# A change to a kernel

A Trainium2 kernel in Tile. Each change is traced through the code before it is run; then its result is given, and at the end why.

## The inputs

From the reference program:

~~~python
D_MODEL = 1024
BATCH = 1
SEQ = 256
DEPTH = 2
GRID_W = 64
CTX_LEN = 256
ROPE_THETA = 10000.0
NORM_EPS = 1e-6
LB_FLOOR = 1e-30
Q_BLOCK = 128
CHUNK = 64
DA_HEADS = 4
DA_QK_DIM = 64
DA_V_DIM = 2 * DA_QK_DIM
HG_HEADS = 4
HG_K_DIM = 64
HG_V_DIM = 64
GD_HEADS = 4
GD_K_DIM = 64
GD_V_DIM = 64
GD_CONV = 3
FFN_CONV = 3
D_FF = 2816
DA_QK_W = DA_HEADS * 2 * DA_QK_DIM
DA_V_W = DA_HEADS * DA_V_DIM
HG_K_W = HG_HEADS * HG_K_DIM
HG_V_W = HG_HEADS * HG_V_DIM
GD_K_W = GD_HEADS * GD_K_DIM
GD_V_W = GD_HEADS * GD_V_DIM
MIX_W = DA_V_W + HG_V_W + GD_V_W
IN_SPLIT = (DA_QK_W, DA_QK_W, DA_V_W, HG_K_W, HG_V_W, 2 * HG_K_W, HG_V_W,
            2 * GD_K_W + GD_V_W, 2 * GD_HEADS, 2 * GD_HEADS, GD_V_W)
IN_COLS = sum(IN_SPLIT)
F32 = jnp.float32
kernel_name = "hybrid_diffattn_hgrn2_gdn_convffn_dit"
_drawn_inputs = setup_inputs
def setup_inputs(seed: int = 0) -> dict:
    key = jax.random.key(seed)
    ks = jax.random.split(key, 24)
    def nrm(k, shape, s):
        return jax.random.normal(k, shape, F32) * s
    dt = jnp.exp(jax.random.uniform(ks[15], (DEPTH, 2, GD_HEADS), F32, math.log(1e-3), math.log(1e-1)))
    return {
        'x': nrm(ks[0], (BATCH, SEQ, D_MODEL), 1.0),
        'c': nrm(ks[1], (BATCH, D_MODEL), 1.0),
        'ctx': nrm(ks[2], (BATCH, CTX_LEN, D_MODEL), 1.0),
        'c_ctx': nrm(ks[3], (D_MODEL,), 1.0),
        'ada_w': nrm(ks[4], (DEPTH, D_MODEL, 6 * D_MODEL), 0.5 * D_MODEL ** -0.5),
        'ada_b': nrm(ks[5], (DEPTH, 6 * D_MODEL), 0.01),
        'norm_g': 1.0 + nrm(ks[6], (DEPTH, 4, D_MODEL), 0.02),
        'w_in': nrm(ks[7], (DEPTH, D_MODEL, IN_COLS), D_MODEL ** -0.5),
        'w_out': nrm(ks[8], (DEPTH, MIX_W, D_MODEL), MIX_W ** -0.5),
        'da_lambda': nrm(ks[9], (DEPTH, 4, DA_QK_DIM), 0.1),
        'da_subln_g': 1.0 + nrm(ks[10], (DEPTH, DA_V_DIM), 0.02),
        'hg_lb_logits': nrm(ks[11], (DEPTH, 2, HG_K_W), 0.1),
        'hg_norm_g': 1.0 + nrm(ks[12], (DEPTH, HG_V_DIM), 0.02),
        'gd_conv_w': nrm(ks[13], (DEPTH, GD_CONV, 2 * GD_K_W + GD_V_W), GD_CONV ** -0.5),
        'gd_a_log': jnp.log(jax.random.uniform(ks[14], (DEPTH, 2, GD_HEADS), F32, 1.0, 16.0)),
        'gd_dt_bias': dt + jnp.log(-jnp.expm1(-dt)),
        'gd_norm_g': 1.0 + nrm(ks[16], (DEPTH, GD_V_DIM), 0.02),
        'ffn_w_up': nrm(ks[17], (DEPTH, D_MODEL, 2 * D_FF), D_MODEL ** -0.5),
        'ffn_conv_w': nrm(ks[18], (DEPTH, FFN_CONV, 2 * D_FF), FFN_CONV ** -0.5),
        'ffn_conv_b': nrm(ks[19], (DEPTH, 2 * D_FF), 0.01),
        'ffn_w_down': nrm(ks[20], (DEPTH, D_FF, D_MODEL), D_FF ** -0.5),
    }
def setup_inputs(seed=0):
    import zlib
    import numpy as np
    out = dict(_drawn_inputs(seed))
    spreads = {}
    factors = {'norm_g': 2.873,
     'da_lambda': 4.228,
     'da_subln_g': 8.0,
     'hg_lb_logits': 8.0,
     'hg_norm_g': 8.0,
     'gd_norm_g': 8.0,
     'ffn_conv_b': 8.0}
    for name, (base, spread) in spreads.items():
        noise = np.random.default_rng([zlib.crc32(name.encode()), seed]).standard_normal(out[name].shape)
        drawn = base * np.exp(spread * noise) if base else spread * noise
        out[name] = jnp.asarray(drawn.astype(out[name].dtype))
    for name, factor in factors.items():
        out[name] = (out[name] * factor).astype(out[name].dtype)
    return out
~~~

## The kernel

This version passes the check below. Parts that the changes do not touch are left out, as marked.

~~~python
import itertools
import math
from contextlib import ExitStack
import numpy as np
import concourse.bacc as bacc
import concourse.bass as bass
import concourse.tile as tile
from concourse import mybir
from concourse.bass_utils import run_bass_kernel_spmd
F32 = mybir.dt.float32
F32R = mybir.dt.float32r
U32 = mybir.dt.uint32
AF = mybir.ActivationFunctionType
ALU = mybir.AluOpType
AX = mybir.AxisListType
PSUM = bass.MemoryType.PSUM
P = 128
D = 1024
KT = 8
DEPTH = 2
NCTX = 256
NTOK = 512
DFF = 2816
GROUPS = [(0, 8), (8, 8), (16, 6)]
EPS = 1e-6
LEVELS = 6
SPLIT = 4
POOL_LO = 3
R2, RAW, WHI, WLO = 16, 4, 3, 2
UPS, HEAD = 6, 6
RATE = 110, 110, 40, 70, 28, 24
GD_Q, GD_K, GD_V, GD_G = 0, 2, 4, 6
HG_Q, HG_G, HG_F, HG_I = 8, 10, 12, 16
DA_K, DA_V, DA_Q = 18, 22, 26
N_IN = 30
def in_columns():
    base = np.cumsum([0, 512, 512, 512, 256, 256, 512, 256, 768, 8, 8, 256])
    daq, dak, dav, hgq, hgi, hgf, hgg, gdq, ga, gb, gdg = base[:11].tolist()
    starts = [gdq + 128 * i for i in range(6)] + [gdg, gdg + 128]
    starts += [hgq, hgq + 128, hgg, hgg + 128]
    starts += [hgf + 128 * i for i in range(4)] + [hgi, hgi + 128]
    starts += [dak + 128 * i for i in range(4)]
    starts += [dav + 128 * i for i in range(4)]
    starts += [daq + 128 * i for i in range(4)]
    ab = []
    for h2 in range(2):
        for kind in (ga, gb):
            for d in range(2):
                for hp in range(2):
                    ab.append(kind + d * 4 + hp * 2 + h2)
    return starts, ab
V_OFF = {}
_n = 0
for _name, _w in (("g", 32), ("adab", 48), ("subln", 1), ("lbl", 4), ("hgn", 1), ("gdn", 1),
                  ("cw", 18), ("fw", 132), ("fb", 44), ("alog", 4), ("dt", 4)):
    V_OFF[_name] = (_n, _w)
    _n += _w
V_N = _n
C_OFF = {}
# ... lines 60 to 65 left out
C_N = _n
def constants():
    c = np.zeros((P, C_N), np.float32)
    def put(name, a):
        o, w = C_OFF[name]
        c[:, o:o + w] = a
# ... lines 72 to 74 left out
    same = (i[:, None] // 64) == (i[None] // 64)
# ... lines 76 to 92 left out
    for lev in range(LEVELS):
        b = 1 << lev
        sib = (r // (2 * b)) == (j // (2 * b))
        rl, jl = (r // b) % 2 == 0, (j // b) % 2 == 0
        hg.append(sib & (rl != jl))
    put("hgm", np.concatenate(hg, 1))
    n_freq = 16
# ... lines 100 to 107 left out
TABLES = {"le": "natural_log_exp_and_others", "silu": "silu_and_others", "sig": "sigmoid_and_others"}
def order_of(d):
    return list(range(8)) if d == 0 else [3, 2, 1, 0, 7, 6, 5, 4]
class Kernel:
    def __init__(self, ctx, tc, I, out, dbg=None):
        self.tc, self.nc, self.I, self.out, self.dbg = tc, tc.nc, I, out, dbg
        self.table, self.table_ins, self.members, self.prev_members = None, None, [], []
        E = ctx.enter_context
        self.cp = E(tc.tile_pool(name="cp", bufs=1))
        self.pool = E(tc.tile_pool(name="pool", bufs=1))
        self.ps = {n: E(tc.tile_pool(name=f"ps{n}", bufs=b, space=PSUM)) for n, b in (("d", 2), ("a", 2), ("g", 2), ("h", 2))}
        self.BUFS = {"h": 8, "g": 5, "fk": 4, "qk": 5, "kq": 2, "r2": R2, "d2": 3, "g2": 3, "h2": 4, "hv": 2, "raw": RAW, "whi": WHI, "wlo": WLO}
        self.uid = 0
        self.ring = itertools.cycle(["g"] * 5 + ["kq"] * 2 + ["fk"] * 4)
        self.memo, self.mod = {}, {}
    def nm(self, s):
        self.uid += 1
        return f"{s}_{self.uid}"
    def pg(self, tag, name, dtype=F32):
        return self.pool.tile([P, 1024], dtype, tag=tag, bufs=self.BUFS[tag], name=self.nm(name))
    def tmp(self, tag, name):
        return self.pool.tile([P, 512], F32, tag=tag, bufs=self.BUFS[tag], name=self.nm(name))
    def alt(self, n):
        return self.nc.gpsimd if n % POOL_LO == 1 else self.nc.vector
    def halves(self, tag, name):
        t = self.pg(tag, name)
        return [t[:, :512], t[:, 512:]]
    def small(self, tag, w, bufs=2):
        return self.pool.tile([P, w], F32, tag=f"s{tag}", bufs=bufs, name=self.nm("s" + tag))
    def bank(self, p, name):
        return self.ps[p].tile([P, 512], F32, tag="b", name=self.nm(name))
    def dump(self, name, ap):
        if self.dbg is not None and name in self.dbg:
            self.nc.sync.dma_start(self.dbg[name], ap)
    def _dep(self, ins, names):
        x = getattr(ins, "ins", ins)
        for n in names:
            self.tc.add_manual_dep(
                x, n, mybir.DependencyInfo(mybir.DependencyClass.NoSync, mybir.DependencyReason.DATA), reason="table order")
        return x.name
    def tables(self, want):
        if self.table == want:
            return
        ins = self.nc.scalar.preload_act_table_set(TABLES[want])
        names = list(self.members)
        if self.table_ins is not None:
            names.append(self.table_ins)
        self.table_ins = self._dep(ins, names)
        self.members = []
        self.table = want
    def act(self, out, in_, func, scale=1.0, bias=None, accum_out=None):
        want = {AF.Exp: "le", AF.Ln: "le", AF.Silu: "silu", AF.Sigmoid: "sig"}.get(func)
        kw = {}
        if bias is not None:
            kw["bias"] = bias
        if accum_out is not None:
            kw["accum_out"] = accum_out
        if want is not None:
            self.tables(want)
        ins = self.nc.scalar.activation(out, in_, func, scale=scale, **kw)
        if want is not None:
            self.members.append(self._dep(ins, [self.table_ins]))
        return ins
    def load_consts(self):
        nc = self.nc
        self.c = self.cp.tile([P, C_N], F32, name="consts")
        self.v = [self.cp.tile([P, V_N], F32, name=f"vec{l}") for l in range(DEPTH)]
        self.cT = self.cp.tile([P, KT, 2], F32, name="cT")
        self.cs = self.cp.tile([P, KT, 32], F32, name="cs")
        nc.sync.dma_start(self.cT, self.I["cT"])
        nc.sync.dma_start(self.c, self.I["consts"])
        nc.sync.dma_start(self.v[0], self.I["vec"][0])
        self.load_x(0)
        nc.vector.memset(self.cs, 0.0)
        self.act(self.cs[:, :, 0:2], self.cT, AF.Silu)
    def load_x(self, ly):
        self.x = []
        for k in range(KT):
            t = self.tmp("r2", "x")
            if ly == 0:
                self.nc.sync.dma_start(t, self.I["xT"][:, k, :])
            else:
                self.nc.sync.dma_start(t[:, NCTX:], self.xs[:, k, :])
            self.x.append(t)
    def C(self, name, a=0, b=None):
        o, w = C_OFF[name]
        return self.c[:, o + a:o + (w if b is None else b)]
    def V(self, ly, name, a=0, b=None):
        o, w = V_OFF[name]
        return self.v[ly][:, o + a:o + (w if b is None else b)]
    def load_raw(self, src, cols):
        raw = self.pg("raw", "raw")
        self.nc.sync.dma_start(raw[:, :cols], src)
        return raw
    def wload(self, src, kg=8, m=128, eng=None):
        nc = self.nc
        cols = kg * m
        raw = self.load_raw(src, cols)
        hi = self.pg("whi", "whi", F32R)
        lo = self.pg("wlo", "wlo", F32R)
        nc.scalar.copy(hi[:, :cols], raw[:, :cols])
        (eng or nc.vector).tensor_sub(lo[:, :cols], raw[:, :cols], hi[:, :cols].bitcast(F32))
        view = lambda t: t[:, :cols].rearrange("p (k m) -> p k m", m=m)
        return view(hi), view(lo)
    def dense(self, ps, w, acts, lo, hi, start=True, stop=True):
        nc = self.nc
        wh, wl = w
        n = len(acts)
        for k in range(n):
            ah, al = acts[k][:, 0, lo:hi], acts[k][:, 1, lo:hi]
            nc.tensor.matmul(ps, wh[:, k, :], ah, start=start and k == 0, stop=False)
            nc.tensor.matmul(ps, wl[:, k, :], ah, start=False, stop=False)
            nc.tensor.matmul(ps, wh[:, k, :], al, start=False, stop=stop and k == n - 1)
    def dense_gen(self, ps, w, acts, lo, hi):
        nc = self.nc
        wh, wl = w
        n = len(acts)
        for k in range(n):
            ah, al = acts[k][:, 0, lo:hi], acts[k][:, 1, lo:hi]
            nc.tensor.matmul(ps, wh[:, k, :], ah, start=k == 0, stop=False)
            nc.tensor.matmul(ps, wl[:, k, :], ah, start=False, stop=False)
            nc.tensor.matmul(ps, wh[:, k, :], al, start=False, stop=k == n - 1)
            if k % 3 == 2:
                yield
    def split_act(self, page, src, lo, hi, eng="v"):
        self.nc.scalar.copy(page[:, 0, lo:hi], src)
        e = self.nc.vector if eng == "v" else self.nc.gpsimd
        e.tensor_sub(page[:, 1, lo:hi], src, page[:, 0, lo:hi].bitcast(F32))
    def act_page(self, tag, name):
        return self.pg(tag, name, F32R).rearrange("p (s t) -> p s t", s=2)
    def ada(self, ly, blocks):
        nc = self.nc
        if ly not in self.mod:
            self.mod[ly] = self.cp.tile([P, 48, 2], F32, name=f"mod{ly}")
        mod = self.mod[ly]
        for j in blocks:
            ps = self.bank("d", "ada")
            for kc in range(4):
                w = self.load_raw(self.I["ada_w"][ly, j, kc], 1024).rearrange("p (k n) -> p k n", k=2)
                for kk in range(2):
                    k = 2 * kc + kk
                    g = k % 4
                    nc.tensor.matmul(ps[32 * g:32 * g + 32, :], self.cs[:, k, :], w[:, kk, :], start=k < 4, stop=k >= 4,
                                     tile_position=(0, 32 * g))
            st = self.tmp("d2", "adas")
            nc.vector.tensor_copy(st, ps)
            ps2 = self.bank("d", "ada2")
            for i in range(4):
                nc.tensor.transpose(ps2[:, 128 * i:128 * i + 128], st[:, i * 128:(i + 1) * 128], self.C("ident"))
            sm = self.small("adr", 8)
            nc.vector.reduce_sum(sm, ps2.rearrange("p (a g s) -> p a s g", a=4, g=4)[:, :, 0:2, :], axis=AX.X)
            nc.vector.tensor_tensor(
                mod[:, 4 * j:4 * j + 4, :], sm.rearrange("p (a s) -> p a s", s=2),
                self.V(ly, "adab", 4 * j, 4 * j + 4).unsqueeze(2).to_broadcast([P, 4, 2]), ALU.add)
    def ada_col(self, ly, piece, k, s):
        return self.mod[ly][:, piece * 8 + k, s:s + 1]
    def ada_scale(self, ly, which, half):
        key = "sc", ly, which, half
        if key not in self.memo:
            t = self.cp.tile([P, 4, 2], F32, name=f"sc{ly}_{which}_{half}")
            c = 8 * (1 if which == 0 else 4) + 4 * half
            g = self.V(ly, "g", 16 * which + 4 * half, 16 * which + 4 * half + 4).unsqueeze(2).to_broadcast([P, 4, 2])
            self.nc.vector.scalar_tensor_tensor(t, self.mod[ly][:, c:c + 4, :], 1.0, g, ALU.add, ALU.mult)
            self.memo[key] = t
        return self.memo[key]
    def ada_gate(self, ly, which):
        if ("gt", ly, which) not in self.memo:
            t = self.cp.tile([P, 8, 2], F32, name=f"gt{ly}_{which}")
            piece = 2 if which == 0 else 5
            g = self.V(ly, "g", 16 * which + 8, 16 * which + 16).unsqueeze(2).to_broadcast([P, 8, 2])
            self.nc.vector.tensor_tensor(t, self.mod[ly][:, piece * 8:piece * 8 + 8, :], g, ALU.mult)
            self.memo["gt", ly, which] = t
        return self.memo["gt", ly, which]
    def streams(self, lo):
        return [(s, 256 * s, 256 * s + 256) for s in range(2) if 256 * s >= lo]
    def sumsq_begin(self):
        return self.bank("a", "ss")
    def sumsq_add(self, ps, k, src, a, b):
        sq = self.tmp("g2", "sq")
        self.nc.scalar.activation(sq[:, a:b], src, AF.Square)
        g = k % 4
        self.nc.tensor.matmul(ps[32 * g:32 * g + 32, a:b], self.C("ones", 0, 32), sq[:, a:b], start=k < 4, stop=k >= 4,
                              tile_position=(0, 32 * g))
    def sumsq_end(self, ps, a, b):
        nc = self.nc
        s1 = self.tmp("h2", "ss1")
        nc.vector.tensor_copy(s1[:, a:b], ps[:, a:b])
        ps2 = self.bank("a", "ss2")
        nc.tensor.matmul(ps2[:, a:b], self.C("ones"), s1[:, a:b], start=True, stop=True)
        r = self.tmp("h2", "rstd")
        self.act(s1[:, a:b], ps2[:, a:b], AF.Ln, scale=1.0 / (32 * D), bias=self.C("eps"))
        self.act(r[:, a:b], s1[:, a:b], AF.Exp, scale=-0.5)
        return r
    def norm_x(self, a, b):
        ps = self.sumsq_begin()
        for k in range(KT):
            self.sumsq_add(ps, k, self.x[k][:, a:b], a, b)
        r = self.sumsq_end(ps, a, b)
        return r
    def norm_mod(self, ly, which, pages, k, r, a, b):
        nc = self.nc
        A = self.ada_scale(ly, which, k // 4)
        t = self.tmp("d2", "xn")
        for s, c, d in self.streams(a):
            if c < b:
                B = self.ada_col(ly, 0 if which == 0 else 3, k, s)
                nc.vector.scalar_tensor_tensor(t[:, c:d], self.x[k][:, c:d], A[:, k % 4, s:s + 1], r[:, c:d], ALU.mult, ALU.mult)
                hi, lo = pages[k][:, 0, c:d], pages[k][:, 1, c:d]
                nc.scalar.activation(hi, t[:, c:d], AF.Identity, bias=B)
                nc.vector.scalar_tensor_tensor(lo, t[:, c:d], B, hi.bitcast(F32), ALU.add, ALU.subtract)
    def norm_all(self, ly, which, pages, a, b):
        r = self.norm_x(a, b)
        for k in range(KT):
            self.norm_mod(ly, which, pages, k, r, a, b)
            yield
    def new_pages(self):
        return [self.act_page("h", "h") for k in range(KT)]
    def residual(self, ly, which, ys, ss, s, a, b):
        nc = self.nc
        r = self.sumsq_end(ss, a, b)
        G = self.ada_gate(ly, which)
        for k in range(KT):
            t = self.tmp("d2", "rs")
            e = nc.gpsimd if k % 2 else nc.vector
            e.tensor_mul(t[:, a:b], ys[k][:, a:b], r[:, a:b])
            nc.vector.scalar_tensor_tensor(self.x[k][:, a:b], t[:, a:b], G[:, k, s:s + 1], self.x[k][:, a:b], ALU.mult, ALU.add)
            yield
    def conv3(self, dst, ps, w3, bias):
        nc = self.nc
        n = dst.shape[1] // 256
        if bias is None:
            nc.scalar.activation(dst, ps, AF.Copy, scale=w3[1])
        else:
            nc.scalar.activation(dst, ps, AF.Identity, scale=w3[1], bias=bias)
        dv = dst.rearrange("p (s t) -> p s t", s=n)
        pv = ps.rearrange("p (s t) -> p s t", s=n)
        nc.vector.scalar_tensor_tensor(dv[:, :, 1:], pv[:, :, :255], w3[0], dv[:, :, 1:], ALU.mult, ALU.add)
        nc.vector.scalar_tensor_tensor(dv[:, :, :255], pv[:, :, 1:], w3[2], dv[:, :, :255], ALU.mult, ALU.add)
    def proj_copy(self, ly, idx, hT, lo, dst):
        w = self.wload(self.I["w_in"][ly, idx], 8, 128)
        ps = self.bank("d", "in")
        yield from self.dense_gen(ps[:, lo:], w, hT, lo, NTOK)
        self.evac(idx, dst[:, lo:], ps[:, lo:])
        yield
    def evac(self, idx, dst, src):
        if idx % 2:
            self.nc.scalar.copy(dst, src)
        else:
            self.nc.vector.tensor_copy(dst, src)
    def proj_part(self, ly, idx, hT, a, b, dst, bank="d"):
        w = self.wload(self.I["w_in"][ly, idx], 8, 128, self.alt(idx) if b - a == 256 else None)
        ps = self.bank(bank, "in")
        yield from self.dense_gen(ps[:, a:b], w, hT, a, b)
        if idx < GD_G:
            self.conv3(dst[:, a:b], ps[:, a:b], [self.V(ly, "cw", 3 * idx + j, 3 * idx + j + 1) for j in range(3)], None)
        else:
            self.evac(idx, dst[:, a:b], ps[:, a:b])
        yield
    def head_end(self, o, gcol, gate, inv_n, ones, lo, p, tag, mtag):
        nc = self.nc
        sq = self.tmp(tag, "fsq")
        nc.scalar.activation(sq[:, lo:], o[:, lo:], AF.Square)
        ps2 = self.bank(p, "fin")
        nc.tensor.matmul(ps2[:, lo:], ones, sq[:, lo:], start=True, stop=True)
        self.act(sq[:, lo:], ps2[:, lo:], AF.Ln, scale=inv_n, bias=self.C("eps"))
        self.act(sq[:, lo:], sq[:, lo:], AF.Exp, scale=-0.5)
        nc.vector.scalar_tensor_tensor(o[:, lo:], o[:, lo:], gcol, sq[:, lo:], ALU.mult, ALU.mult)
        if gate is not None:
            nc.vector.tensor_mul(o[:, lo:], o[:, lo:], gate[:, lo:])
        page = self.act_page(mtag, "mix")
        self.split_act(page, o[:, lo:], lo, NTOK, "g")
        return page
    def bmm(self, pv, L, R, items):
        for n, c in enumerate(items):
            l, r = L(c), R(c)
            for h in (0, 64):
                self.nc.tensor.matmul(pv[h:h + 64, n], l[h:h + 64], r[h:h + 64], start=True, stop=True)
    def relay(self, p, dst, srcs):
        nc = self.nc
        ps = self.bank(p, "rel")
# ... lines 388 to 394 left out
        for h in range(2):
            for q in range(2):
# ... lines 397 to 399 left out
                else:
                    nc.vector.tensor_copy(o, i)
    def gdn_gates(self, ly, ab):
        nc = self.nc
        ps = self.bank("g", "abt")
        pv = ps[:, 0:64].rearrange("p (c j) -> p c j", j=8)
        for c in range(8):
            for h2 in range(2):
                nc.tensor.matmul(pv[64 * h2:64 * h2 + 64, c, :], ab[0:16, 64 * c:64 * c + 64], self.C("ident", 8 * h2, 8 * h2 + 8)[0:16],
                                 start=True, stop=True)
        a = self.small("a", 32)
        beta = self.small("beta", 32)
        v5 = lambda t: t.rearrange("p (hp hf s c) -> p hp hf s c", hp=2, hf=2, s=2)
        for hp in range(2):
            for d in range(2):
                j = d * 2 + hp
                src = lambda j: pv[:, :, j].rearrange("p (hf c) -> p hf c", hf=2)
                nc.vector.tensor_scalar(v5(a)[:, hp, :, 1 - d, :], src(j), self.V(ly, "dt", j, j + 1), None, ALU.add)
                nc.vector.tensor_copy(v5(beta)[:, hp, :, 1 - d, :], src(4 + j))
        self.act(beta, beta, AF.Exp, scale=-1.0)
        nc.vector.tensor_scalar(beta, beta, 1.0, None, ALU.add)
# ... lines 421 to 434 left out
        ps = self.bank("g", "gc")
        pg = ps[:, 0:64]
        lv = la.rearrange("p (q s c) -> p q s c", s=2, c=4)
        for s in range(2):
            po = pg[:, 16 * s:16 * s + 16].rearrange("p (q c) -> p q c", c=4)
            for h in (0, 64):
                nc.tensor.matmul(po[h:h + 64], self.C("inc2", 64 * s, 64 * s + 64)[h:h + 64], lv[h:h + 64, :, s, :], start=True, stop=True)
        nc.tensor.matmul(pg[:, 32:64], self.C("bones"), la, start=True, stop=True)
        gc = self.small("gc", 32)
        nc.vector.tensor_copy(gc.rearrange("p (q s c) -> p s q c", s=2, c=4), pg[:, 0:32].rearrange("p (s q c) -> p s q c", s=2, c=4))
        kd = self.small("kd", 32)
        nc.vector.tensor_tensor(kd, pg[:, 32:64], gc, ALU.subtract)
        nc.vector.tensor_scalar(kd, kd, 0.0, None, ALU.min)
        self.act(kd, kd, AF.Exp)
        be = self.small("be", 32)
# ... lines 450 to 452 left out
    def gdn(self, ly, hp, G, kq, v, last, res):
# ... lines 454 to 468 left out
        for hf in range(2):
# ... lines 470 to 496 left out
            N = X[:, 0:256]
# ... lines 498 to 522 left out
                def joint(c0, c1, bit0):
                    ap = MT[:, 256 * bit0 + 64 * c0:256 * bit0 + 64 * c0 + 1]
                    return bass.AP(tensor=ap.tensor, offset=ap.offset,
                                   ap=[list(ap.ap[0]), [2 * b, (c1 - c0) * 32 // b], [b + (256 if bit0 == 0 else -256), 2], [1, b]])
# ... lines 527 to 549 left out
            U, wT, kt, Sst = X, pC[:, 512:1024], bk, MT
            def scaled(dst, src, n):
                nc.gpsimd.tensor_tensor(s4(dst), two(src), sel(n).rearrange("p (s c) -> p s c", s=2).unsqueeze(3).to_broadcast([P, 2, 4, 64]), ALU.mult)
            scaled(bk, ktok, "be")
# ... lines 554 to 564 left out
            def pair(t, i):
                ap = t[:, 64 * (3 - i):64 * (3 - i) + 1]
                return bass.AP(tensor=ap.tensor, offset=ap.offset, ap=[list(ap.ap[0]), [64 + 128 * i, 2], [1, 64]])
# ... lines 568 to 609 left out
    def hgrn_lb(self):
        nc = self.nc
        l = [self.V(i, "lbl") for i in range(DEPTH)]
        m, e0, e1, s, r = (self.small(f"lb{i}", 4, 1) for i in range(5))
        nc.vector.tensor_tensor(m, l[0], l[1], ALU.max)
        nc.vector.tensor_sub(e0, l[0], m)
        nc.vector.tensor_sub(e1, l[1], m)
        self.act(e0, e0, AF.Exp)
        self.act(e1, e1, AF.Exp)
        nc.vector.tensor_add(s, e0, e1)
        nc.vector.reciprocal(r, s)
        nc.vector.tensor_mul(e0, e0, r)
        nc.vector.tensor_mul(e1, e1, r)
        self.lbs = []
        for ly in range(DEPTH):
            lb = self.cp.tile([P, 4], F32, name=f"lb{ly}")
            om = self.cp.tile([P, 4], F32, name=f"om{ly}")
            fl = self.cp.tile([P, 4], F32, name=f"fl{ly}")
            if ly == 0:
                nc.vector.tensor_sub(lb, e0, e0)
            else:
                nc.vector.tensor_add(lb, e0, e1)
                nc.vector.tensor_sub(lb, lb, e0)
            nc.vector.tensor_scalar(om, lb, -1.0, 1.0, ALU.mult, ALU.add)
            nc.vector.tensor_scalar(fl, lb, 1e-30, None, ALU.max)
            self.lbs.append((om, fl))
# ... lines 636 to 651 left out
    def hgrn(self, ly, hp, FK, hi, q, gate, last, res):
        nc = self.nc
        w0 = 4 if last else 0
        lo = 64 * w0
# ... lines 656 to 678 left out
        def scores(kk, qq):
            ps = self.bank("h", "hs")
            self.bmm(wk(ps)[:, w0:], kk, qq, range(w0, 8))
            return ps
        ps = scores(lambda w: kd[:, 64 * w:64 * w + 64], lambda w: q[:, 64 * w:64 * w + 64])
        nc.scalar.copy(Stot[:, lo:], ps[:, lo:])
        yield
        for lev in range(LEVELS):
            b = 1 << lev
            nb = 512 // b
            def joint(t, a, e):
                ap = t[:, 0, a:e]
                return bass.AP(tensor=ap.tensor, offset=ap.offset,
                               ap=[list(ap.ap[0]), [2 * b, (e - a) // (2 * b)], [512 + b, 2], [1, b]])
# ... lines 693 to 697 left out
            T = Tl[lev]
            def tot(a, first):
                s0, i0, step = (0, 2 * (a // (2 * b)) + 1, nb - 1) if first else (1, 2 * (a // (2 * b)) + 1, -nb - 1)
                ap = T[:, s0, i0:i0 + 1]
                return bass.AP(tensor=ap.tensor, offset=ap.offset,
                               ap=[list(ap.ap[0]), [2, (NTOK - a) // (2 * b)], [step, 2], [0, b]])
# ... lines 704 to 740 left out
    def da_lambda(self, ly):
        nc = self.nc
        lam_init = 0.8 - 0.6 * math.exp(-0.3 * ly)
        lt = self.tmp("d2", "lam")
        nc.sync.dma_start(lt[:, :256], self.I["lam"][ly])
        l = lt[:, :256].rearrange("p (a b d) -> p a b d", a=2, b=2)
        pr = lt[:, 256:384].rearrange("p (a d) -> p a d", a=2)
# ... lines 748 to 751 left out
        nl = self.cp.tile([P, 1], F32, name=f"nlam{ly}")
        nc.vector.tensor_sub(nl, s[:, 1:2], s[:, 0:1])
        nc.vector.tensor_scalar(nl, nl, -lam_init, None, ALU.add)
        gs = self.cp.tile([P, 1], F32, name=f"subg{ly}")
        nc.vector.tensor_scalar(gs, self.V(ly, "subln"), 1.0 - lam_init, None, ALU.mult)
        return nl, gs
    def da_values(self, dv):
        ps = self.bank("a", "vt")
        for tt in range(4):
            self.nc.tensor.transpose(ps[:, 128 * tt:128 * tt + 128], dv[:, 128 * tt:128 * tt + 128], self.C("ident"))
        vt = self.pool.tile([P, 512], F32, tag="vt", bufs=2, name=self.nm("vt"))
        self.nc.scalar.copy(vt, ps)
        return vt
    def rope(self, t):
        nc = self.nc
        t = t[:, NCTX:]
        ps = self.bank("a", "rope")
        nc.tensor.matmul(ps[:, :256], self.C("perm"), t, start=True, stop=True)
        r = self.tmp("d2", "rope")[:, :256]
        nc.vector.tensor_tensor(r, ps[:, :256], self.C("sin"), ALU.mult)
        nc.vector.tensor_tensor(t, t, self.C("cos"), ALU.mult)
        nc.vector.tensor_tensor(t, t, r, ALU.add)
    def da(self, ly, h, q, k, vt, nl, gs, last, res):
        nc = self.nc
        lo = NCTX if last else 0
        o = self.tmp("r2", "do")
        for s, a, b in self.streams(lo):
            nk = 2 if s == 0 else 4
            wts = []
            for qt in range(2):
                e, rc = [], []
                for m in range(2):
                    ps = self.bank("a", "sc")
                    nc.tensor.matmul(ps[:, :128 * nk], q[64 * m:64 * m + 64, a + 128 * qt:a + 128 * qt + 128],
                                     k[64 * m:64 * m + 64, :128 * nk], start=True, stop=True)
                    mx = self.small("mx", 1, 4)
                    nc.vector.reduce_max(mx, ps[:, :128 * nk], axis=AX.X)
# ... lines 789 to 792 left out
                    nc.vector.reciprocal(sm, sm)
                    e.append(em)
                    rc.append(sm)
                nc.vector.tensor_tensor(rc[1], rc[1], nl, ALU.mult)
                nc.vector.tensor_scalar(e[0], e[0], rc[0], None, ALU.mult)
# ... lines 798 to 803 left out
                nc.scalar.copy(wt[:, :128 * nk], pt[:, :128 * nk])
                wts.append(wt)
                yield
            po = self.bank("a", "do")
# ... lines 808 to 812 left out
            yield
        res[h] = self.head_end(o, gs, None, 1.0 / 128, self.C("ones"), lo, "a", "r2", "qk")
        yield
    def weave(self, *lists, until=None):
        gens = [[g, n, 0.0] for g, n in lists]
        stop = lists[until][0] if until is not None else None
        while gens:
            x = min(gens, key=lambda x: x[2])
            try:
                next(x[0])
                x[2] += 1.0 / x[1]
            except StopIteration:
                gens.remove(x)
                if x[0] is stop:
                    return
    def mixers(self, ly, hT, last, pending):
        nc = self.nc
        qlo = NCTX if last else 0
        ab = self.tmp("r2", "ab")
        kq = [self.pg("kq", "kq").rearrange("p (s t) -> p s t", s=2) for hp in range(2)]
        gv = [self.tmp("r2", "gv") for hp in range(2)]
        gg, hg, hq = [[None] * 2 for i in range(3)]
        hf = [None] * 4
        R = {}
        tiles = []
        for hp in range(2):
            tiles += [(GD_K + hp, kq[hp][:, 0, :]), (GD_Q + hp, kq[hp][:, 1, :]), (GD_V + hp, gv[hp])]
        late = [(base + i, (l, i)) for base, l, n in ((HG_F, hf, 4), (HG_Q, hq, 2), (HG_G, hg, 2), (GD_G, gg, 2)) for i in range(n)]
        banks = iter("aahh" if ly == 0 else "")
        def part(idx, dst, a, b, bank="d"):
            if a >= qlo or idx // 2 not in (GD_Q // 2, GD_G // 2, HG_Q // 2, HG_G // 2):
                if isinstance(dst, tuple):
                    l, i = dst
                    if l[i] is None:
                        l[i] = self.tmp("r2", "raw")
                    dst = l[i]
                yield from self.proj_part(ly, idx, hT, a, b, dst, bank)
        def head(a, b, more):
            w = self.wload(self.I["w_ab"][ly], 8, 16)
            ps = self.bank("g", "ab")
            self.dense(ps[0:16, a:b], w, hT, a, b)
            nc.vector.tensor_copy(ab[0:16, a:b], ps[0:16, a:b])
            yield
            for n, (idx, dst) in enumerate(tiles + more):
                yield from part(idx, dst, a, b, "d" if n < 2 else next(banks, "d"))
        def tail():
            for n, (idx, dst) in enumerate(late):
                yield from part(idx, dst, NCTX if last and n < 4 else qlo if n >= 4 else 0, NTOK)
        if last:
            self.weave((head(0, NCTX, late[:4]), HEAD * 3), (pending, 16))
            self.weave((head(NCTX, NTOK, []), 1))
        else:
            self.weave((head(0, NTOK, []), 1))
        for idx, dst in tiles:
            l = qlo if idx // 2 == GD_Q // 2 else 0
            self.act(dst[:, l:], dst[:, l:], AF.Silu)
        G = self.gdn_gates(ly, ab)
        nl, gs = self.da_lambda(ly)
        mix = {}
        def gd():
            for hp in range(2):
                go = {}
                yield from self.gdn(ly, hp, G, kq[hp], gv[hp], last, go)
                mix[6 + hp] = self.head_end(go[hp], self.V(ly, "gdn"), gg[hp], 1.0 / 64, self.C("bones"), qlo, "g", "r2", "g")
                yield
        gd = gd()
        self.weave((tail(), 30), (gd, RATE[5]), until=0)
        for t in hq + hg + gg:
            self.act(t[:, qlo:], t[:, qlo:], AF.Silu)
        FK = self.hgrn_gates(ly, hf)
        vts = {}
        def in_proj():
            seq = [("hi", HG_I, i, 0) for i in range(2)]
            for i in range(4):
                seq += [("dk", DA_K, i, 0), ("dv", DA_V, i, 0), ("dq", DA_Q, i, qlo)]
            for n, base, i, lo in seq:
                if n == "dk":
                    page = self.pg("qk", "qk")
                t = {"dk": lambda: page[:, :512], "dq": lambda: page[:, 512:]}.get(n, lambda: self.tmp("r2", "raw"))()
                yield from self.proj_copy(ly, base + i, hT, lo, t)
                if n in ("dk", "dq"):
                    self.rope(t)
                elif n == "dv":
                    vts[i] = self.da_values(t)
                R[n, i] = t
            R["done"] = True
        def hgr(hp):
            while "done" not in R:
                yield
            yield from self.hgrn(ly, hp, FK[hp], R["hi", hp], hq[hp], hg[hp], last, mix)
        def att():
            for h in range(4):
                while ("dq", h) not in R:
                    yield
                yield from self.da(ly, h, R["dq", h], R["dk", h], vts[h], nl, gs, last, mix)
        gens = [(in_proj(), RATE[0]), (gd, RATE[1]), (hgr(0), RATE[2]), (hgr(1), RATE[2] - 1), (att(), RATE[3])]
        if ly == 0:
            gens.append((self.ada_gen([(0, j) for j in range(4, 12)] + [(1, j) for j in range(12)]), RATE[4]))
        self.weave(*gens)
        return [mix[i] for i in range(8)]
    def ada_gen(self, blocks):
        for ly, j in blocks:
            self.ada(ly, [j])
            yield
    def out_proj(self, ly, mix, ss, a, b):
        for m in range(KT):
            w = self.wload(self.I["w_out"][ly, m], eng=self.alt(m))
            ps = self.bank("d", "op")
            self.dense(ps[:, a:b], w, mix, a, b)
            self.nc.vector.tensor_copy(self.ys[m][:, a:b], ps[:, a:b])
            self.sumsq_add(ss, m, ps[:, a:b], a, b)
            yield
    def sub_end(self, ly, which, ss, s, a, b, pages):
        yield from self.residual(ly, which, self.ys, ss, s, a, b)
        if pages is not None:
            yield from self.norm_all(ly + which, 1 - which, pages, a, b)
    def sub_layer(self, ly, which, lo, work, pages):
        chain = None
        for s, a, b in self.streams(lo):
            ss = self.sumsq_begin()
            gens = [(work(ss, a, b), KT)]
            if chain is not None:
                gens.append((chain, 16))
            self.weave(*gens)
            chain = self.sub_end(ly, which, ss, s, a, b, pages)
        return chain
    def ffn_up(self, ly, f, half, hT, a, b, u):
        ft = half * 22 + f
        w = self.wload(self.I["w_up"][ly, ft], eng=self.alt(half) if b - a == 256 else None)
        ps = self.bank("d", "up")
        self.dense(ps[:, a:b], w, hT, a, b)
        self.conv3(u[:, a:b], ps[:, a:b], [self.V(ly, "fw", 3 * ft + j, 3 * ft + j + 1) for j in range(3)],
                   self.V(ly, "fb", ft, ft + 1))
    def ffn_gate(self, us, lo):
        self.act(us[0][:, lo:], us[0][:, lo:], AF.Silu)
        self.nc.gpsimd.tensor_mul(us[0][:, lo:], us[0][:, lo:], us[1][:, lo:])
        page = self.act_page(next(self.ring), "gT")
        self.split_act(page, us[0][:, lo:], lo, NTOK, "g")
        return page
    def ffn(self, ly, hT, lo, pending):
        nc = self.nc
        ys = None
        if lo:
            self.weave((pending, 1))
        for gi, (f0, fn) in enumerate(GROUPS):
            gT = []
            f = f0
            if gi == 0 and lo == 0:
                us = [self.halves("qk", "u") for i in range(SPLIT)]
                def part(a, b):
                    for i in range(SPLIT):
                        for half in range(2):
                            self.ffn_up(ly, i, half, hT, a, b, us[i][half])
                            yield
                self.weave((part(0, NCTX), UPS), (pending, 16))
                self.weave((part(NCTX, NTOK), 1))
                gT = [self.ffn_gate(u, lo) for u in us]
                f = SPLIT
            for f in range(f, f0 + fn):
                us = self.halves("qk", "u")
                for half in range(2):
                    self.ffn_up(ly, f, half, hT, lo, NTOK, us[half])
                gT.append(self.ffn_gate(us, lo))
            if ys is None:
                ys = self.ys = [self.tmp("r2", "yf") for m in range(KT)]
            def down(ss, a, b):
                for m in range(KT):
                    w = self.wload(self.I[f"w_down{gi}"][ly, m], fn, eng=self.alt(m) if b - a == 256 else None)
                    ps = self.bank("d", "dn")
                    self.dense(ps[:, a:b], w, gT, a, b)
                    if gi == 0:
                        nc.vector.tensor_copy(ys[m][:, a:b], ps[:, a:b])
                    else:
                        nc.vector.tensor_tensor(ys[m][:, a:b], ys[m][:, a:b], ps[:, a:b], ALU.add)
                    if ss is not None:
                        self.sumsq_add(ss, m, ys[m][:, a:b], a, b)
                    yield
            if gi < len(GROUPS) - 1:
                self.weave((down(None, lo, NTOK), 1))
            else:
                pages = self.new_pages() if ly == 0 else None
                return pages, self.sub_layer(ly, 1, lo, down, pages)
    def run(self):
        nc = self.nc
        self.xs = nc.dram_tensor("x_spill", (P, KT, 256), F32, kind="Internal").ap()
        self.load_consts()
        r = self.norm_x(0, NTOK)
        hT = self.new_pages()
        for h in range(2):
            self.ada(0, [h, h + 2])
            for k in range(4 * h, 4 * h + 4):
                self.norm_mod(0, 0, hT, k, r, 0, NTOK)
        nc.sync.dma_start(self.v[1], self.I["vec"][1])
        self.hgrn_lb()
        pending = None
        for ly in range(DEPTH):
            last = ly == DEPTH - 1
            lo = NCTX if last else 0
            if ly:
                pending = self.spill(pending)
            mix = self.mixers(ly, hT, last, pending)
            self.load_x(ly)
            for i, p in enumerate(mix):
                self.dump(f"mix{i}_{ly}", p.bitcast(F32))
            hT = self.new_pages()
            self.ys = [self.tmp("r2", "y") for m in range(KT)]
            pending = self.sub_layer(ly, 0, lo, lambda ss, a, b: self.out_proj(ly, mix, ss, a, b), hT)
            hT, pending = self.ffn(ly, hT, lo, pending)
        for k, _ in enumerate(pending):
            nc.sync.dma_start(self.out[:, k, :], self.x[k][:, NCTX:])
    def spill(self, chain):
        for n, _ in enumerate(chain):
            if n < KT:
                self.nc.sync.dma_start(self.xs[:, n, :], self.x[n][:, NCTX:])
            yield
def pack(inp):
    f = lambda a: np.ascontiguousarray(np.asarray(a, dtype=np.float32))
    A = {}
    x, ctx = f(inp["x"])[0], f(inp["ctx"])[0]
    tok = np.concatenate([ctx, x], 0)
    A["xT"] = f(tok.reshape(NTOK, KT, P).transpose(2, 1, 0))
    cc = np.stack([f(inp["c_ctx"]), f(inp["c"])[0]], -1)
    A["cT"] = f(cc.reshape(KT, P, 2).transpose(1, 0, 2))
    A["consts"] = constants()
    starts, ab = in_columns()
    w = f(inp["w_in"]).reshape(DEPTH, KT, P, -1)
    A["w_in"] = f(np.stack([w[..., s:s + 128] for s in starts], 1).transpose(0, 1, 3, 2, 4)).reshape(DEPTH, N_IN, P, 1024)
    A["w_ab"] = f(w[..., ab].transpose(0, 2, 1, 3)).reshape(DEPTH, P, 128)
    w = f(inp["w_out"]).reshape(DEPTH, KT, P, KT, P)
    A["w_out"] = f(w.transpose(0, 3, 2, 1, 4)).reshape(DEPTH, KT, P, 1024)
    w = f(inp["ffn_w_up"]).reshape(DEPTH, KT, P, 44, P)
    A["w_up"] = f(w.transpose(0, 3, 2, 1, 4)).reshape(DEPTH, 44, P, 1024)
    w = f(inp["ffn_w_down"]).reshape(DEPTH, 22, P, KT, P)
    for gi, (f0, fn) in enumerate(GROUPS):
        A[f"w_down{gi}"] = f(w[:, f0:f0 + fn].transpose(0, 3, 2, 1, 4)).reshape(DEPTH, KT, P, fn * P)
    w = f(inp["ada_w"]).reshape(DEPTH, 4, 2, P, 12, 512)
    A["ada_w"] = f(w.transpose(0, 4, 1, 3, 2, 5)).reshape(DEPTH, 12, 4, P, 1024)
    v = np.zeros((DEPTH, P, V_N), np.float32)
    def put(ly, name, a):
        o, wd = V_OFF[name]
        v[ly, :, o:o + wd] = a
    cols = lambda a: np.asarray(a).reshape(-1, P).T
    for ly in range(DEPTH):
        put(ly, "g", cols(inp["norm_g"][ly]))
        put(ly, "adab", cols(inp["ada_b"][ly]))
        put(ly, "subln", cols(inp["da_subln_g"][ly]))
        put(ly, "lbl", cols(inp["hg_lb_logits"][ly]))
        put(ly, "hgn", np.tile(np.asarray(inp["hg_norm_g"][ly]), 2)[:, None])
        put(ly, "gdn", np.tile(np.asarray(inp["gd_norm_g"][ly]), 2)[:, None])
        put(ly, "cw", np.asarray(inp["gd_conv_w"][ly]).reshape(3, 6, P).transpose(2, 1, 0).reshape(P, 18))
        put(ly, "fw", np.asarray(inp["ffn_conv_w"][ly]).reshape(3, 44, P).transpose(2, 1, 0).reshape(P, 132))
        put(ly, "fb", cols(inp["ffn_conv_b"][ly]))
        for name, src in (("alog", "gd_a_log"), ("dt", "gd_dt_bias")):
            a = np.asarray(inp[src][ly]).reshape(2, 2, 2)
            put(ly, name, np.concatenate([np.broadcast_to(a[:, :, h2].reshape(1, 4), (64, 4)) for h2 in range(2)], 0))
    A["vec"] = v
    A["lam"] = f(np.broadcast_to(f(inp["da_lambda"]).reshape(DEPTH, 1, 256), (DEPTH, P, 256)))
    return A
def build(nc, tc, I, out, dbg=None):
    with ExitStack() as ctx:
        Kernel(ctx, tc, I, out, dbg).run()
def kernel(**inputs):
    arrays = pack(inputs)
    nc = bacc.Bacc("TRN2", target_bir_lowering=False, num_devices=1)
    I = {n: nc.dram_tensor(n, a.shape, mybir.dt.from_np(a.dtype), kind="ExternalInput").ap() for n, a in arrays.items()}
    out = nc.dram_tensor("outT", (P, KT, 256), F32, kind="ExternalOutput").ap()
    with tile.TileContext(nc) as tc:
        build(nc, tc, I, out)
    r = run_bass_kernel_spmd(nc, [arrays], core_ids=[0])
    y = r.results[0]["outT"]
    return np.ascontiguousarray(np.transpose(y, (2, 1, 0))).reshape(1, 256, D)
~~~

## The check

Each version is built for the chip and then run in the instruction-level simulator with its race detector on. The run must end, and the outputs must be finite and agree with the reference within bounds. A version can fail by a data race, a semaphore race, a deadlock, NaN or inf, wrong values, a read of memory that it has not written, or a refusal by the build. The simulator fills memory that was never written with NaN and refuses most reads of bytes that still belong to an earlier tile. Tile gives a tile its slot at its first write; tiles of one tag take their slots in the order in which the code first writes them, while other ready work may be reordered; a deadlock over slots is found when the kernel is built. The race detector takes semaphore waits and drains, with what follows from them, as order. Queue order serves between TensorE's matmuls and transposes, except in the row-tile case below; on another engine it does not order a compute instruction's write after an earlier compute instruction's read, whatever the distance. It also counts as data races, when nothing orders them, two engines on one PSUM bank and 32-partition quadrant, reads included; two matmuls from different row tiles of one tiling mode into one bank and quadrant; and two Pool instructions in which different Q7 cores both read or both write the same 16 partitions, the cores being counted from each operand's start partition. A wait on an engine's compute instruction covers its earlier compute instructions. Most reads of SBUF or PSUM bytes last written under another tensor's name are refused, padding included.

## Change 1, to the kernel above

~~~diff
--- before.py
+++ after.py
@@ -26,6 +26,7 @@
 LEVELS = 6
 SPLIT = 4
 POOL_LO = 3
+EARLY = 2
 R2, RAW, WHI, WLO = 16, 4, 3, 2
 UPS, HEAD = 6, 6
 RATE = 110, 110, 40, 70, 28, 24
@@ -195,29 +196,29 @@
     def V(self, ly, name, a=0, b=None):
         o, w = V_OFF[name]
         return self.v[ly][:, o + a:o + (w if b is None else b)]
-    def load_raw(self, src, cols):
-        raw = self.pg("raw", "raw")
+    def load_raw(self, src, cols, tag="raw"):
+        raw = self.pg(tag, "raw")
         self.nc.sync.dma_start(raw[:, :cols], src)
         return raw
-    def wload(self, src, kg=8, m=128, eng=None):
+    def wload(self, src, kg=8, m=128, eng=None, tags=("raw", "whi", "wlo")):
         nc = self.nc
         cols = kg * m
-        raw = self.load_raw(src, cols)
-        hi = self.pg("whi", "whi", F32R)
-        lo = self.pg("wlo", "wlo", F32R)
+        raw = self.load_raw(src, cols, tags[0])
+        hi = self.pg(tags[1], "whi", F32R)
+        lo = self.pg(tags[2], "wlo", F32R)
         nc.scalar.copy(hi[:, :cols], raw[:, :cols])
         (eng or nc.vector).tensor_sub(lo[:, :cols], raw[:, :cols], hi[:, :cols].bitcast(F32))
         view = lambda t: t[:, :cols].rearrange("p (k m) -> p k m", m=m)
         return view(hi), view(lo)
-    def dense(self, ps, w, acts, lo, hi, start=True, stop=True):
+    def dense(self, ps, w, acts, lo, hi, k0=0, k1=None):
         nc = self.nc
         wh, wl = w
         n = len(acts)
-        for k in range(n):
+        for k in range(k0, n if k1 is None else k1):
             ah, al = acts[k][:, 0, lo:hi], acts[k][:, 1, lo:hi]
-            nc.tensor.matmul(ps, wh[:, k, :], ah, start=start and k == 0, stop=False)
+            nc.tensor.matmul(ps, wh[:, k, :], ah, start=k == 0, stop=False)
             nc.tensor.matmul(ps, wl[:, k, :], ah, start=False, stop=False)
-            nc.tensor.matmul(ps, wh[:, k, :], al, start=False, stop=stop and k == n - 1)
+            nc.tensor.matmul(ps, wh[:, k, :], al, start=False, stop=k == n - 1)
     def dense_gen(self, ps, w, acts, lo, hi):
         nc = self.nc
         wh, wl = w
@@ -235,7 +236,7 @@
         e.tensor_sub(page[:, 1, lo:hi], src, page[:, 0, lo:hi].bitcast(F32))
     def act_page(self, tag, name):
         return self.pg(tag, name, F32R).rearrange("p (s t) -> p s t", s=2)
-    def ada(self, ly, blocks):
+    def ada(self, ly, blocks, tags=("raw",)):
         nc = self.nc
         if ly not in self.mod:
             self.mod[ly] = self.cp.tile([P, 48, 2], F32, name=f"mod{ly}")
@@ -243,7 +244,7 @@
         for j in blocks:
             ps = self.bank("d", "ada")
             for kc in range(4):
-                w = self.load_raw(self.I["ada_w"][ly, j, kc], 1024).rearrange("p (k n) -> p k n", k=2)
+                w = self.load_raw(self.I["ada_w"][ly, j, kc], 1024, tags[kc % len(tags)]).rearrange("p (k n) -> p k n", k=2)
                 for kk in range(2):
                     k = 2 * kc + kk
                     g = k % 4
@@ -354,9 +355,9 @@
             self.nc.scalar.copy(dst, src)
         else:
             self.nc.vector.tensor_copy(dst, src)
-    def proj_part(self, ly, idx, hT, a, b, dst, bank="d"):
+    def proj_part(self, ly, idx, hT, a, b, dst):
         w = self.wload(self.I["w_in"][ly, idx], 8, 128, self.alt(idx) if b - a == 256 else None)
-        ps = self.bank(bank, "in")
+        ps = self.bank("d", "in")
         yield from self.dense_gen(ps[:, a:b], w, hT, a, b)
         if idx < GD_G:
             self.conv3(dst[:, a:b], ps[:, a:b], [self.V(ly, "cw", 3 * idx + j, 3 * idx + j + 1) for j in range(3)], None)
@@ -838,23 +839,47 @@
         for hp in range(2):
             tiles += [(GD_K + hp, kq[hp][:, 0, :]), (GD_Q + hp, kq[hp][:, 1, :]), (GD_V + hp, gv[hp])]
         late = [(base + i, (l, i)) for base, l, n in ((HG_F, hf, 4), (HG_Q, hq, 2), (HG_G, hg, 2), (GD_G, gg, 2)) for i in range(n)]
-        banks = iter("aahh" if ly == 0 else "")
-        def part(idx, dst, a, b, bank="d"):
+        def part(idx, dst, a, b):
             if a >= qlo or idx // 2 not in (GD_Q // 2, GD_G // 2, HG_Q // 2, HG_G // 2):
                 if isinstance(dst, tuple):
                     l, i = dst
                     if l[i] is None:
                         l[i] = self.tmp("r2", "raw")
                     dst = l[i]
-                yield from self.proj_part(ly, idx, hT, a, b, dst, bank)
+                yield from self.proj_part(ly, idx, hT, a, b, dst)
+        def finish(idx, dst, ps, a, b):
+            if idx is None:
+                nc.vector.tensor_copy(ab[0:16, a:b], ps[0:16, a:b])
+            elif idx < GD_G:
+                self.conv3(dst[:, a:b], ps[:, a:b], [self.V(ly, "cw", 3 * idx + j, 3 * idx + j + 1) for j in range(3)], None)
+            else:
+                self.evac(idx, dst[:, a:b], ps[:, a:b])
         def head(a, b, more):
             w = self.wload(self.I["w_ab"][ly], 8, 16)
             ps = self.bank("g", "ab")
             self.dense(ps[0:16, a:b], w, hT, a, b)
-            nc.vector.tensor_copy(ab[0:16, a:b], ps[0:16, a:b])
+            finish(None, None, ps, a, b)
             yield
             for n, (idx, dst) in enumerate(tiles + more):
-                yield from part(idx, dst, a, b, "d" if n < 2 else next(banks, "d"))
+                yield from part(idx, dst, a, b)
+        def first():
+            todo = [(None, None, "g")] + [(idx, dst, p) for (idx, dst), p in zip(tiles, "ddaahh")][:EARLY]
+            run = []
+            for n, (idx, dst, p) in enumerate(todo):
+                kg, m = (8, 16) if idx is None else (8, 128)
+                src = self.I["w_ab"][ly] if idx is None else self.I["w_in"][ly, idx]
+                w = self.wload(src, kg, m, tags=("qk", "fk", "qk") if n % 2 else ("fk", "qk", "fk"))
+                ps = self.bank(p, "in")
+                out = ps[0:m, :]
+                self.dense(out, w, hT, 0, NTOK, 0, 4)
+                run.append((idx, dst, ps, out, w))
+            pending()
+            for idx, dst, ps, out, w in run:
+                self.dense(out, w, hT, 0, NTOK, 4)
+                finish(idx, dst, ps, 0, NTOK)
+            yield
+            for idx, dst in tiles[EARLY:]:
+                yield from part(idx, dst, 0, NTOK)
         def tail():
             for n, (idx, dst) in enumerate(late):
                 yield from part(idx, dst, NCTX if last and n < 4 else qlo if n >= 4 else 0, NTOK)
@@ -862,7 +887,7 @@
             self.weave((head(0, NCTX, late[:4]), HEAD * 3), (pending, 16))
             self.weave((head(NCTX, NTOK, []), 1))
         else:
-            self.weave((head(0, NTOK, []), 1))
+            self.weave((first(), 1))
         for idx, dst in tiles:
             l = qlo if idx // 2 == GD_Q // 2 else 0
             self.act(dst[:, l:], dst[:, l:], AF.Silu)
@@ -998,13 +1023,16 @@
         self.load_consts()
         r = self.norm_x(0, NTOK)
         hT = self.new_pages()
-        for h in range(2):
-            self.ada(0, [h, h + 2])
+        def mods(h):
+            self.ada(0, [h, h + 2], ("raw", "g"))
             for k in range(4 * h, 4 * h + 4):
                 self.norm_mod(0, 0, hT, k, r, 0, NTOK)
-        nc.sync.dma_start(self.v[1], self.I["vec"][1])
-        self.hgrn_lb()
-        pending = None
+        def rest():
+            mods(1)
+            nc.sync.dma_start(self.v[1], self.I["vec"][1])
+            self.hgrn_lb()
+        mods(0)
+        pending = rest
         for ly in range(DEPTH):
             last = ly == DEPTH - 1
             lo = NCTX if last else 0
~~~

### Trace

1. The diff in order.
- `EARLY = 2`: a count used in `first()`.
- `load_raw`/`wload`: tags become arguments; defaults stay raw/whi/wlo.
- `dense`: `start`/`stop` are replaced by a k range `k0..k1`; start is k == 0, stop is k == n-1.
- `ada`: its raw pages alternate over `tags`.
- `proj_part`, `part`, `head`: the bank argument is dropped; all use "d". `finish` is added.
- `first()`: for ly 0, three weights load into fk/qk pages, half the k range runs, then `pending()`, then the other half.
- `run`: `mods(0)` runs before `mixers`; `rest` (mods(1), the vec[1] load, `hgrn_lb`) becomes `pending`.

2. Does any caller still pass `start`/`stop` or a bank? The printed `dense` calls are in `head`, `out_proj`, `ffn_up` and `down`, each with six positional arguments or fewer. `proj_part` is called only from `part`. The parts left out (gdn, hgrn, da) show no `dense` call; their products go by `bmm` or direct matmul. Closed by those call lines.

3. Layer 0 trace order. `load_consts`, `norm_x`, `hT = self.new_pages()` (tile() calls only, slots at first write), then `mods(0)`: `ada(0,[0,2])` followed by norm_mod k = 0..3. Norm_mod for k<4 needs `ada_scale(0,0,0)`: c = 8*1 + 0 = 8, mod columns 8..11, which is block j=2 (4*2 = 8..11). `ada_col` piece 0, k 0..3 is columns 0..3, block 0. Both are written. mods(1): j = 1 gives 4..7, j = 3 gives 12..15; `ada_scale` half 1 reads c = 12..15. Good.

4. `first()`, layer 0: `mixers(0, hT, False, rest)`. `todo` is parsed as `[(None,None,"g")] + [...][:EARLY]`; the slice binds to the comprehension, so it has 3 entries: ab on g, GD_K+0 on d, GD_Q+0 on d. `tiles` order is (K0, Q0, V0, K1, Q1, V1), so `tiles[2:]` continues at V0. None is lost or doubled.

5. Slots of fk and qk: fk has 4, qk 5. n=0 uses ("fk","qk","fk"): two fk, one qk. n=1 uses ("qk","fk","qk"): one fk, two qk. n=2: two fk, one qk. Totals: fk 5, qk 4. fk exceeds its 4 slots. The order of fk first writes: raw0, lo0, hi1, raw2, lo2. The fifth, lo2, needs slot 0, raw0, to be released. raw0's readers are the `scalar.copy` to hi0 and the `tensor_sub` to lo0, with no later access. These depend only on the DMA. So raw0 frees before any second-half matmul, and lo2 can take it. No cycle.

6. qk: hi0, raw1, lo1, hi2: four of five. The next qk user in ly 0 is `in_proj` "dk" and head_end's "qk" pages, later in code. fk next goes to hgrn gates' pages, in left-out lines; these wait for second-half matmuls, which precede them in code. No back dependence from the matmuls on those pages.

7. PSUM d has 2 banks. K0 takes one, Q0 the other, at the first matmul of each, before `pending()`. Inside `pending()`, `mods(1)` calls `ada(0,[1,3])`, and `ada` does `ps = self.bank("d","ada")`, then `ps2 = self.bank("d","ada2")`. Are both d slots still held? K0's bank is last read by `conv3` in `finish`, traced after `pending()`. Its second half, `self.dense(out, w, hT, 0, NTOK, 4)`, reads hT[4..7], which norm_mod k = 4..7 writes, which reads `self.mod[0]` columns 4..7 and 12..15, written from ada's ps2 on d.

8. Thus: ada's bank d needs the release of K0's or Q0's bank. That release follows their second-half matmuls. Those need hT[4], written by norm_mod 4 inside mods(1), which needs mod blocks 1 and 3, which need ada's bank. A cycle, if both d slots are given to K0 and Q0 first.

9. Could ada get its slots before them? Slots go at the first write, and tiles of one tag are first written in code order. Code order on tag "b" of pool psd: ada blocks 0, 2 (two banks each, freed by `tensor_copy` and `reduce_sum`), then K0, Q0, then ada block 1. Bank K0's first write is matmul k=0 in the first half, which precedes. So ada block 1 must follow K0 and Q0 and waits for one of them. The ab product is on g and does not hold d.

10. Is `self.ps["d"]` really two buffers? `for n, b in (("d", 2), ("a", 2), ("g", 2), ("h", 2))`: eight banks of 2 KiB, all of PSUM. `bank` gives tag "b" with no override of bufs. Two exactly. The zip string "ddaahh" with EARLY=2 selects the two "d" entries, so both are taken, neither from a or h.

11. Does anything else give mod columns by another route? `norm_mod(…, k=4)` calls `ada_scale(ly, which, 1)`, memoized on half 1 and built from `self.mod[0]` 12..15; nothing prior writes it. So the dependency is real and not only of tracing. Even with dependencies per tile, the second half's k=4 matmul reads page `acts[4][:, 0, lo:hi]`, written only by norm_mod 4.

12. Remaining places. `ada` with "g": pages kc odd on tag g (5 slots), released after their matmuls; harmless. `hgrn_lb` now runs mid-way; vec[1] is loaded before it, and `self.lbs` is read later by the gates. Bank sharing: the ab rows 0:16 in g are one group in its own bank, first with start at k=0, and continued without start in the second half; nothing else starts in that bank. For ly 1 `pending` is `spill(...)`, a generator, passed to weave as before.

13. Weighing. The slot cycle on PSUM pool d is met on every schedule: K0 and Q0 hold both banks until matmuls over hT[4..7], which wait for ada blocks 1 and 3, which wait for a bank of d. It is found while building, before anything runs. No other fault was found. The forecast is a deadlock at the build.

Verdict before the run: it deadlocks (chance of passing: 3 in 100).

### Result

The version deadlocked.

~~~text
DeadlockException: Deadlock detected!
Tile ada_66_288 (needed by I-291, InstMatmult from kernel.py::251) is waiting for a slot of tag 'b' of pool 'psd' (bufs=2); all of that tag's slots are held by in_61_256, in_65_275.
Tile raw_91_443 (needed by I-444, InstDMACopy from kernel.py::201) is waiting for a slot of tag 'raw' of pool 'pool' (bufs=4); all of that tag's slots are held by raw_67_289, raw_69_297, raw_75_316, raw_77_324.
If the tiles on a line above must be live at the same time, raise bufs= for their tag or give some of them another tag.
  line 1107, in kernel: with tile.TileContext(nc) as tc:
~~~

## Trying a fix

Steps 7 to 10 found this. The first line is their cycle: in_61_256 and in_65_275 are K0's and Q0's banks, and ada_66_288 is block 1's. The second line follows from it: raw_91_443, V0's weight, waits for four raw pages of blocks 1 and 3.

~~~diff
--- before.py
+++ after.py
@@ -864,5 +864,5 @@
                 yield from part(idx, dst, a, b)
         def first():
-            todo = [(None, None, "g")] + [(idx, dst, p) for (idx, dst), p in zip(tiles, "ddaahh")][:EARLY]
+            todo = [(None, None, "g")] + [(idx, dst, p) for (idx, dst), p in zip(tiles, "aahhdd")][:EARLY]
             run = []
             for n, (idx, dst, p) in enumerate(todo):
~~~

K0 and Q0 now hold both banks of pool a across `pending()`, where `ada` needs only d and nothing takes a. The banks of `norm_x` on a are done by then. Pages peak at four of four in fk and four of five in qk, since raw0 is free early; r2 gains its first mixer tiles only after the x pages are read. The remaining risk is an ordering or slot fault that the deadlock hid, in left-out lines most likely. Chance of passing: 88 in 100.

The patched version passed the check.

The pass confirms that both blocks of the one `ada` call in `pending()` build with K0 and Q0 on `a`; the patched version was not run on a chip. The patch cures the fault and keeps the split, the early weights and `EARLY = 2`. The forecast's remaining risk guessed at left-out lines, and no fault showed there. The `"dd"` at the end of `"aahhdd"` was not exercised: with `EARLY` at 6 both `d` banks would be taken again.

## Why change 1 failed

The rule is that a tile waits, when all slots of its tag are held, until an earlier tile of that tag releases one, so work traced between the halves of a product cannot need a bank whose release waits for that work. It comes from the slot rule given with the check and from the message. The kernel before the change protected these lines by finishing all `ada` calls of `mods(0)` and `mods(1)`, then written as one loop in `run`, before `mixers`.

On a chip. The build stops while the instructions are being ordered, so no program exists and nothing reaches a chip.

The trace in hindsight. Steps 7 to 9 decided it, and step 10 confirmed the count of banks. The message bears them out. Step 2 has one incomplete list: "The printed `dense` calls are in `head`, `out_proj`, `ffn_up` and `down`" omits the two in `first()`, with seven and six arguments, which are legal; its conclusion stands. The recount of fk 5 and qk 4 holds. Step 6 rests on left-out lines for the later fk pages and for which tile takes qk next. The `raw` line of the message, a consequence of the same cycle, was not foreseen. The first result does not test the fk and qk reuse, but the patched version keeps it and passed.

To carry over. When an accumulation is split so that other traced work runs between its halves, check whether that work takes a slot from the pool tag which the open accumulators already fill, and whether the second half needs that work's result.
